# A change to a kernel

A Trainium2 kernel in raw Bass. Each change is traced through the code before it is run; then its result is given, and at the end why.

## The inputs

From the reference program:

~~~python
D_MODEL = 1024
BATCH = 1
SEQ = 256
DEPTH = 1
CTX_LEN = 256
GRID_W = 64
EPS = 1e-6
N_MOD = 9
D_FF = 2816
M_HEADS = 4
M_HD = 128
M_W = M_HEADS * M_HD
CONV_W = 3
CHUNK = 128
POOL_WINDOWS = (2, 4, 8, 16)
POOL_GROUPS = len(POOL_WINDOWS)
POOL_W = 512
POOL_GW = POOL_W // POOL_GROUPS
MIX_W = M_W + POOL_W
M_COLS = 3 * M_W + 4 * M_HEADS
IN_COLS = M_COLS + POOL_W
DEPTH_2 = 2
CHUNK_2 = 64
Q_BLOCK = 128
N_BRANCHES = 3
BRANCH_WIDTH = 512
SB_HEADS = 8
SB_HEAD_DIM = BRANCH_WIDTH // SB_HEADS
CONV_CHANNELS = BRANCH_WIDTH
CONV_WIDTH = 31
GLA_HEADS = 4
GLA_KEY_DIM = BRANCH_WIDTH // 2
GLA_VALUE_DIM = BRANCH_WIDTH
GLA_HEAD_K = GLA_KEY_DIM // GLA_HEADS
GLA_HEAD_V = GLA_VALUE_DIM // GLA_HEADS
GLA_GATE_RANK = 16
GLA_GATE_TAU = 16.0
NORM_EPS = 1e-6
IN_WIDTHS = (
    BRANCH_WIDTH, BRANCH_WIDTH, BRANCH_WIDTH,
    2 * CONV_CHANNELS,
    GLA_KEY_DIM, GLA_KEY_DIM, GLA_VALUE_DIM,
    GLA_VALUE_DIM,
    GLA_GATE_RANK,
    N_BRANCHES * D_MODEL,
)
def setup_inputs(seed=0):
    out = dict(first_inputs(seed))
    for name, value in second_inputs(seed + 1).items():
        if name != "x":
            out[name + "_2"] = value
    return out
def setup_inputs(seed=0):
    import zlib
    import numpy as np
    out = dict(_drawn_inputs(seed))
    spreads = {}
    factors = {'conv_b': 3.141,
     'i_bias': 6.059,
     'head_norm': 2.898,
     'conv_ln_b_2': 5.466,
     'gla_b_alpha_2': 8.0}
    for name, (base, spread) in spreads.items():
        noise = np.random.default_rng([zlib.crc32(name.encode()), seed]).standard_normal(out[name].shape)
        drawn = base * np.exp(spread * noise) if base else spread * noise
        out[name] = __import__('jax').numpy.asarray(drawn.astype(out[name].dtype))
    for name, factor in factors.items():
        out[name] = (out[name] * factor).astype(out[name].dtype)
    return out
~~~

## The kernel

This version passes the check below. Parts that the changes do not touch are left out, as marked.

~~~python
from contextlib import ExitStack
import numpy as np
import concourse.bass as bass
from concourse import mybir
F32 = mybir.dt.float32
F32R = mybir.dt.float32r
U16 = mybir.dt.uint16
ALU = mybir.AluOpType
ACT = mybir.ActivationFunctionType
AX = mybir.AxisListType.X
D, T, FF = 1024, 256, 2816
EPS = 1e-6
# ... lines 13 to 26 left out
NCOL = _at
# ... lines 28 to 66 left out
MODS = (0, 2, 1, 3, 6, 7, 8, 9, 4, 5, 12, 13, 10, 11, 14, 15, 16, 17)
# ... lines 68 to 80 left out
class Tables:
    def __init__(self, I):
        self.I = I
        self.units, self.subs, self.spent = [], [], []
        self.bank, self.uses, self.turn = {}, [0] * 8, 0
# ... lines 86 to 89 left out
        self.slot, self.due, self.before, self.holder = [], [], [], [None] * NSPL
# ... lines 91 to 105 left out
    def place(self):
# ... lines 107 to 109 left out
        if s in self.guard:
            kind, key, due, _ = self.guard.pop(s)
# ... lines 112 to 137 left out
        bank = self.dealt.get(key, bank)
        b = self.turn % 8 if bank is None else bank
        self.bank[key] = (b, self.uses[b])
# ... lines 141 to 164 left out
    def rows(self, src, n, chunk=None):
        w = src.shape[1]
        self.unit([(slice(0, n * w), n, src.rearrange("(k p) n -> p k n", p=128))], min(1024, n * w), max(1, n * w // 1024), chunk)
    def cols(self, w, c, width):
# ... lines 169 to 175 left out
    def mod(self, nb, bank=None):
# ... lines 177 to 193 left out
    def settle(self, bank=None):
# ... lines 195 to 241 left out
    def walk(self):
        I = self.I
# ... lines 244 to 340 left out
    def beside(self, g):
# ... lines 342 to 345 left out
        if g == 3:
            self.product(("v", "c"), 2, lambda: self.cols(w, 512, 512))
            self.product(("gin", "c"), 1, lambda: self.cols(w, 1536, 128))
        if g == 4:
            self.product(("u", "c"), 2, lambda: self.cols(w, 0, 512))
# ... lines 351 to 360 left out
    def latent(self):
        w = self.I["w_in"]
        self.product(("v", "x"), 2, lambda: self.cols(w, 512, 512))
        self.product(("og",), 2, lambda: self.cols(w, 1024, 512))
# ... lines 365 to 367 left out
        self.product(("gin", "x"), 1, lambda: self.cols(w, 1536, 128))
        self.product(("u", "x"), 2, lambda: self.cols(w, 0, 512))
        self.take("gi", "x")
        self.take("gf", "x")
        self.product(("pu",), 2, lambda: self.cols(w, 1552, 512))
# ... lines 373 to 395 left out
    def mixer(self, l):
        w = self.I["w_in_2"][l]
        put = lambda name, banks, c, width: self.product((name, l), banks, lambda: self.cols(w, c, width))
# ... lines 399 to 433 left out
        self.take("var", l, bank=turn(5))
# ... lines 435 to 449 left out
class Memory:
    def __init__(self, nc, stack, I, out):
        self.nc, self.I, self.out = nc, I, out
# ... lines 453 to 457 left out
        self.free = [sem(f"bank_free{i}") for i in range(8)]
        self.dve, self.act = sem("dve_step"), sem("act_step")
        self.pair_hi, self.xt_done = sem("pair_hi_done"), sem("xt_half_done")
        self.sil_done, self.sumsq, self.rstd, self.normed, self.x_new = (sem(n) for n in (
            "silu_done", "sumsq_done", "rstd_done", "normed_done", "x_half_new"))
        self.ld_cols, self.ld_ident, self.ld_x, self.ld_ctx, self.ld_sel = (sem(f"ld_{n}") for n in ("cols", "ident", "x", "ctx", "sel"))
# ... lines 464 to 485 left out
        self.eps_set, self.head_sum, self.head_root, self.conv_root = (sem(n) for n in ("eps_set", "head_sum", "head_root", "conv_root"))
# ... lines 487 to 496 left out
    def place(self):
# ... lines 498 to 508 left out
        self.cols, o = self.at(o, "cols", [128, NCOL + 3])
# ... lines 510 to 597 left out
        self.S, o = self.at(o, "S", [128, 8, 2, 129])
# ... lines 599 to 643 left out
    def place_mixer(self, o):
# ... lines 645 to 651 left out
        self.hst2, o = self.at(o, "hst2", [128, 4, 8])
        self.gv, o = self.at(o, "gv", [128, 2, 512])
        self.uC, o = self.at(o, "uC", [128, 4, 286])
# ... lines 655 to 668 left out
class Sync:
    def __init__(self, m, e):
        for u, sources in enumerate(m.t.units):
# ... lines 672 to 690 left out
            for part, n, src in sources:
# ... lines 692 to 695 left out
                e.dma_start(dst, src).then_inc(m.raw_in[u % NRAW], 16)
# ... lines 697 to 705 left out
class Pool:
    def __init__(self, m, e):
        self.m, self.e, self.t = m, e, m.t
        self.nstat, self.nsum, self.nfloor, self.nmean, self.nconv = 8, 16, 0, 0, 0
        I, t = m.I, m.t
        bias = lambda k: I["b_mod"][0:1, MODS[k] * 512:MODS[k] * 512 + 512]
        e.wait_ge(m.dve, 1)
        for k in range(2):
            e.dma_start(m.brow[0:2, k, :], bias(k).partition_broadcast(2)).then_inc(m.ld_bmod[k], 16)
        for k in range(2, 18):
# ... lines 716 to 719 left out
            if k == 12:
                e.dma_start(m.gb[:, :], I["gate_b"]).then_inc(m.ld_gate, 16)
                e.dma_start(m.wk[:, :, :], I["w_k"].rearrange("h d e -> d h e")).then_inc(m.ld_gate, 16)
                e.wait_ge(m.normed, 12)
# ... lines 724 to 743 left out
            if k < EARLY:
                e.dma_start(m.brow[0:2, k % 2, :], bias(k).partition_broadcast(2)).then_inc(m.ld_bmod[k % 2], 16)
            else:
# ... lines 747 to 749 left out
                e.dma_start(m.brow[0:1, k % 2, :], bias(k)).then_inc(m.ld_bmod[k % 2], 16)
# ... lines 751 to 764 left out
        for l in range(2):
            for j in range(3):
# ... lines 767 to 769 left out
                if j != 1:
                    floor = self.spread()
# ... lines 772 to 815 left out
    def rooted(self, o, mean, done):
# ... lines 817 to 819 left out
        e.tensor_tensor(o, mean, m.cols[:, NCOL:NCOL + mean.shape[-1]], ALU.pow).then_inc(done, 1)
# ... lines 821 to 824 left out
    def spread(self):
        m, e = self.m, self.e
        st, fl = self.stat(), self.stat()
        self.squared()
        self.squared()
        e.tensor_scalar(st[:, 2:4], st[:, 0:2], EPS, None, ALU.add).then_inc(m.mean_done, 1)
        self.rooted(st[:, 4:6], st[:, 2:4], m.pool_rstd)
        e.tensor_scalar(fl[:, 0:2], st[:, 0:2], 4 * EPS, 4 * EPS * EPS, ALU.mult, ALU.add).then_inc(m.floor_done, 1)
        self.nfloor += 1
        return fl
    def last(self, keys, res, renorm, late=False, floor=None):
        m, e = self.m, self.e
        st = [self.stat() for _ in range(2)]
# ... lines 838 to 841 left out
        for i in range(2):
# ... lines 843 to 846 left out
            e.tensor_scalar(st[i][:, 4:5], st[i][:, 1:2], st[i][:, 0:1], EPS / res ** 2 if floor is None else floor[:, i:i + 1],
# ... lines 848 to 851 left out
    def both(self, st, res, renorm):
        m = self.m
        for i in range(2):
            self.added(st[i], EPS / res ** 2)
# ... lines 856 to 858 left out
    def normalize(self):
        s = self.stat()
        self.added(s, EPS)
        self.rooted(s[:, 3:4], s[:, 4:5], self.m.pool_rstd)
class Tensor:
# ... lines 864 to 879 left out
    def evacuated(self, *key):
        b, n = self.t.bank[key]
        self.e.wait_ge(self.m.free[b], n + 1)
# ... lines 883 to 955 left out
    def turned(self, key, half, src):
        bank, full = self.bank(*key, half)
        for c in range(4):
            k = 4 * half + c
            ins = self.e.transpose(bank[:, c * 128:c * 128 + 128], src[:, k * 128:k * 128 + 128], self.m.ident[:, :])
        ins.then_inc(full, 1)
    def shape_z(self, key, i):
        m = self.m
        for half in range(2):
            self.nn += 1
            self.e.wait_ge(m.normed, self.nn)
# ... lines 967 to 982 left out
    def own(self, s, i):
        if s in (0, 2) and self.source[i]:
            self.evacuated(*self.source[i], s // 2)
        elif s in (0, 2):
            self.e.wait_ge(self.m.xt_done, self.ready[i] - (s == 0))
# ... lines 988 to 993 left out
        bank, full = self.bank("mod", nb)
# ... lines 995 to 1028 left out
        bank, full = self.bank("mod2", nb, 0)
# ... lines 1030 to 1035 left out
    def ffn(self, f, xT, shape, ahead, lead, tail, spots):
        m, e = self.m, self.e
        hTh, hTl = m.ffn[min(f, 2)][:2]
        self.product([("up", f, 0), ("up", f, 1)], xT, 2, 4, 2, 512, self.own, lead=lead, hooks={(0, spots[0]): lambda: shape(1)})
# ... lines 1040 to 1071 left out
    def first_block(self):
# ... lines 1073 to 1077 left out
        for half in range(2):
            for i in range(2):
                e.wait_ge(m.normed, 2 * i + half + 1)
# ... lines 1081 to 1098 left out
        self.own(2, 0)
        self.own(2, 1)
# ... lines 1101 to 1121 left out
        bank, full = self.bank("kt", i)
# ... lines 1123 to 1134 left out
    def beside(self, g):
# ... lines 1136 to 1140 left out
        if g == 3:
            self.product([("v", "c")], cT, 2, 4, 2, 512, lambda s, i: self.own(s, 2 + i))
# ... lines 1143 to 1161 left out
    def latent(self):
        m, e = self.m, self.e
        xT = (m.xTh, m.xTl)
        self.product([("v", "x"), ("og",)], xT, 2, 4, 2, 512, self.own, lead=6, hooks={(0, 5): lambda: self.shape_z(("sh1", 1), 1)})
# ... lines 1166 to 1189 left out
        bank, full = self.bank("TO", "x")
# ... lines 1191 to 1201 left out
        bank, full = self.bank("AO")
# ... lines 1203 to 1229 left out
        bank, full = self.bank("AV", k)
# ... lines 1231 to 1249 left out
    def mixer(self, l):
        m, e = self.m, self.e
        xT = (m.xTh, m.xTl)
        self.product([("gate0", l), ("gate5", l)], xT, 2, 4, 2, 512, self.own, lead=8,
# ... lines 1254 to 1265 left out
        bank, full = self.bank("la", l)
# ... lines 1267 to 1271 left out
        def values(p):
            b, _ = self.t.bank["bo", l, p // 2]
# ... lines 1274 to 1293 left out
        def scores(p):
# ... lines 1295 to 1298 left out
            for i, n in ((0, 256), (1, 128)):
                for x, (bank, _) in enumerate(pair):
# ... lines 1301 to 1366 left out
        self.product([("gate4", l)], xT, 2, 4, 2, 512, self.idle, between={0: lambda: averaged(1, "var")})
# ... lines 1368 to 1401 left out
class Scalar:
    def __init__(self, m, e):
# ... lines 1404 to 1407 left out
        e.dma_start(m.cols[:, 0:NCOL], m.I["cols"]).then_inc(m.ld_cols, 16)
# ... lines 1409 to 1416 left out
    def own(self):
        self.na += 1
        self.e.wait_ge(self.m.act, self.na)
    def fill(self):
# ... lines 1421 to 1441 left out
        elif q in t.paired:
            for k in range(8):
                a = t.gains[q][0] + k
                ins = e.activation(wh[:, k, :], raw[:, k, :], ACT.Copy, scale=m.cols[:, a:a + 1])
            ins.then_inc(m.whi_done, 1)
        else:
            a, n = t.gains[q]
            for k in range(n):
                c = slice(k * width // n, (k + 1) * width // n)
                ins = e.activation(wh[:, c], raw[:, c], ACT.Copy, scale=m.cols[:, a + k:a + k + 1])
# ... lines 1452 to 1460 left out
    def stream(self, nsub, lead=0, spot=1, before=None, then=None, between={}, each=None):
        if lead:
            ahead = self.used + self.pending
            self.force(ahead + min(lead, spot + 2))
            before()
            self.force(ahead + lead)
            if then:
                then()
            for _ in range(self.pending + lead):
                self.use()
            self.pending = 0
        for u in range(lead, nsub):
            self.force(self.used + 1)
            self.use()
            if u in between:
                between[u]()
            if each:
                each()
    def filled(self, *key):
        b, n = self.t.bank[key]
        self.e.wait_ge(self.m.full[b], n + 1)
        return self.m.psum[b], self.m.free[b]
    def evacuated(self, *key):
        b, n = self.t.bank[key]
        self.e.wait_ge(self.m.free[b], n + 1)
# ... lines 1486 to 1488 left out
    def hi(self, dst, src):
        self.n.pair += 1
        self.e.activation(dst, src, ACT.Copy).then_inc(self.m.pair_hi, 1)
    def square(self, ss, src, scale=1.0):
# ... lines 1493 to 1495 left out
        self.e.activation(self.m.junk[:, 0:src.shape[-1]], src, ACT.Square, scale=scale, accum_out=ss).then_inc(self.m.sumsq, 1)
    def shift(self, key, half, j, s, xTh, i):
        m, e = self.m, self.e
        sc, sh, k = m.gcol[:, j, s, :], m.modc[:, j, 0, s, :], 4 * half
        bank, free = self.filled(*key, half)
# ... lines 1501 to 1503 left out
        for c in range(4):
            ins = e.activation(full[:, c, :], bank[:, c * 128:c * 128 + 128], ACT.Identity,
                               scale=sc[:, k + c:k + c + 1], bias=sh[:, k + c:k + c + 1])
# ... lines 1507 to 1519 left out
    def gained(self, key, i):
        for half in range(2):
            bank, _ = self.filled(*key, half)
            self.hi(self.m.xTh[:, 4 * half:4 * half + 4, i * 128:i * 128 + 128], bank[:, :].rearrange("p (c n) -> p c n", c=4))
    def normalize(self, x, z, ready=None, loaded=None):
# ... lines 1525 to 1534 left out
        for half in range(2):
            c = slice(half * 512, half * 512 + 512)
            e.activation(z[:, c], x[:, c], ACT.Copy, scale=st[:, 3:4]).then_inc(m.normed, 1)
    def renormalize(self, x, z, ready, between):
# ... lines 1539 to 1546 left out
        for half in range(2):
            c = slice(half * 512, half * 512 + 512)
            e.activation(z[:, c], x[:, c], ACT.Copy, scale=st[:, 3:4]).then_inc(m.normed, 1)
# ... lines 1550 to 1563 left out
    def words(self, f, g):
        m, e = self.m, self.e
        hTh, _, words, _, _, turned = m.hidden(f)[:6]
# ... lines 1567 to 1573 left out
    def gate(self, f, g, sil, rs=None):
        m, e = self.m, self.e
        for i in range(2):
            bank, _ = self.filled("up", f, g, i)
            if g >= 2:
                self.evacuated("up", f, g - 2, i)
            e.activation(sil[:, 2 * (g % 2) + i, :], bank[:, 0:256], ACT.Silu, scale=1.0 if rs is None else rs[:, i:i + 1]).then_inc(m.sil_done, 1)
    def ffn(self, f, scaled, renorm, ahead, lead, tail, spot, fills):
# ... lines 1582 to 1589 left out
        def scales():
            nonlocal rs
            st, _ = self.stat(), self.stat()
# ... lines 1593 to 1597 left out
        self.stream(8, lead=lead, spot=spot, before=before, then=scales if scaled else None)
# ... lines 1599 to 1611 left out
    def last(self, nsub, keys, res, renorm, ahead, tail, fills, late=False, between={}):
        m, e = self.m, self.e
        pre, weighed, new, norm, shaped, new1, norm1 = FILLS[fills]
        st = [self.stat() for _ in range(2)]
        def weigh(half, i):
            bank, _ = self.filled(*keys[half][i])
# ... lines 1618 to 1652 left out
        bank, free = self.filled("up", f, g, 0)
# ... lines 1654 to 1658 left out
    def hide_rows(self, f, g):
        m, e = self.m, self.e
        hg = m.first[3]
        for i in range(2):
            bank, _ = self.filled("up", f, g, i)
# ... lines 1664 to 1676 left out
    def first_block(self):
# ... lines 1678 to 1680 left out
        e.activation(m.sct[:, :, 0:2], m.cols[:, CV["c"]:CV["c"] + 16].rearrange("p (k s) -> p k s", s=2), ACT.Silu).then_inc(m.c_silu, 1)
        e.wait_ge(m.ld_ctx, 16)
        st = [self.stat() for _ in range(2)]
# ... lines 1684 to 1686 left out
        for i in range(2):
            self.n.rstd += 1
            e.wait_ge(m.rstd, self.n.rstd)
            for half in range(2):
                c = slice(half * 512, half * 512 + 512)
                e.activation(m.zc[:, i, c], m.xc[:, i, c], ACT.Copy, scale=st[i][:, 3:4]).then_inc(m.normed, 1)
# ... lines 1693 to 1698 left out
        self.stream(8, between={5: lambda: self.hide("c", 0)})
# ... lines 1700 to 1708 left out
        st = [self.stat() for _ in range(2)]
        for u in range(2 * NG):
            self.force(self.used + 1)
            if u == NG - 1:
                for i in range(2):
                    bank, _ = self.filled("dn", "c", 0, 0, i)
# ... lines 1715 to 1718 left out
        def post(i):
            bank, _ = self.filled("dn", "c", 0, 1, i)
# ... lines 1721 to 1736 left out
    def log_gates(self, part, R):
# ... lines 1738 to 1742 left out
        self.own()
        e.activation(t1, t1, ACT.Exp, scale=-1.0).then_inc(m.act, 1)
        self.own()
        e.activation(t1, t1, ACT.Ln, bias=1.0).then_inc(m.lf_log, 1)
    def context_gates(self):
        m, e = self.m, self.e
        e.wait_ge(m.po_dve, 1)
        for c in range(2):
            cs = slice(c * 128, c * 128 + 128)
            ins = e.activation(m.Rc[:, 1, cs], m.Rc[:, 5, cs], ACT.Exp, bias=m.mst[:, 5 + c:6 + c])
# ... lines 1753 to 1758 left out
    def keys(self, tiles, kt):
        for n, i in enumerate(tiles):
            bank, free = self.filled("kt", i)
            self.e.activation(kt[:, n, :], bank[:, :], ACT.Copy, scale=float(128) ** -0.5).then_inc(free, 1)
# ... lines 1763 to 1778 left out
    def latent(self):
        m, e = self.m, self.e
        self.stream(8, lead=6, spot=5, before=lambda: self.shape(("sh1", 1), 1, 0, m.xTh))
# ... lines 1782 to 1788 left out
        self.stream(4, between={0: lambda: self.log_gates("x", m.Rx), 1: self.latent_conv, 3: self.decays})
# ... lines 1790 to 1793 left out
        for h in range(4):
            bank, _ = self.filled("qk", h)
# ... lines 1796 to 1807 left out
        for k in range(8):
            row = k // 4 * 32 + k % 4
            bank, _ = self.filled("E", k)
            if k >= 4:
                self.filled("AV", k - 4)
            for i in range(2):
                ins = e.activation(m.E[:, k % 4, i * 128:i * 128 + 128], bank[:, i * 128:i * 128 + 128], ACT.Exp, bias=m.Cx[:, i, row:row + 1])
# ... lines 1815 to 1827 left out
        for h in range(2):
            bank, _ = self.filled("ho", "ml", h)
            self.hi(m.xTh[:, 2 * h:2 * h + 2, :].rearrange("p c n -> p (c n)"), bank[:, :])
        self.force(self.used + 6)
    def attended(self, k):
        m, e = self.m, self.e
        bank, free = self.filled("AV", k)
        e.wait_ge(m.den_done, k + 1)
        for i in range(2):
            ins = e.activation(m.fullb[:, i, k * 128:k * 128 + 128], bank[:, i * 256:i * 256 + 128], ACT.Copy, scale=m.den[:, k, 2 + i:3 + i])
        ins.then_inc(free, 1)
    def decays(self):
# ... lines 1840 to 1844 left out
        e.activation(m.PO[:, 3, :], m.PO[:, 3, :], ACT.Exp, scale=-1.0)
        for c in range(2):
            cs = slice(c * 128, c * 128 + 128)
            e.activation(m.PO[:, 1, cs], cm[:, cs], ACT.Exp, scale=-1.0, bias=m.mst[:, 2 + c:3 + c])
            ins = e.activation(m.PO[:, 5, cs], w[:, cs], ACT.Exp, bias=m.mst[:, 7 + c:8 + c])
# ... lines 1850 to 1855 left out
    def mixer(self, l):
# ... lines 1857 to 1859 left out
        def evac(o, func, *key, scale=1.0, cols=slice(0, 512)):
            bank, free = self.filled(*key)
            e.activation(o, bank[:, cols], func, scale=scale).then_inc(free, 1)
        self.stream(8, lead=8, spot=7, before=before)
# ... lines 1864 to 1869 left out
            evac(m.sg[:, 2 * i:2 * i + 2, :].rearrange("p c n -> p (c n)"), ACT.Sigmoid, "cg", l, i)
        self.stream(4)
        for name, o, scale in (("sq", m.qT, 64.0 ** -0.5), ("sk", m.kT, 1.0)):
            self.stream(4)
            for i in range(2):
                evac(o[:, 2 * i:2 * i + 2, :].rearrange("p c n -> p (c n)"), ACT.Copy, name, l, i, scale=scale)
        self.stream(4)
        for i in range(2):
            evac(m.sv[:, i, :], ACT.Copy, "sv", l, i)
        self.stream(1)
        self.stream(2)
        evac(m.gq[:, :, :].rearrange("p c n -> p (c n)"), ACT.Copy, "gq", l, 0, scale=64.0 ** -0.5)
        self.stream(4)
        for i in range(2):
            e.wait_ge(m.gv_done, 2 * l + i + 1)
            evac(m.gr[:, i, 0:256], ACT.Silu, "gvr", l, i, cols=slice(256, 512))
        self.stream(2)
        for i in range(2):
            evac(m.gr[:, i, 256:512], ACT.Silu, "gr", l, i, cols=slice(0, 256))
        e.preload_act_table_set("natural_log_exp_and_others")
        l1 = m.l1[:, :, :].rearrange("p t n -> p (t n)")
        bank, _ = self.filled("la", l)
        e.activation(l1, bank[:, :], ACT.Abs).then_inc(m.act, 1)
        self.own()
        e.activation(l1, l1, ACT.Exp, scale=-1.0).then_inc(m.act, 1)
        self.own()
        e.activation(l1, l1, ACT.Ln, bias=1.0).then_inc(m.la_ln, 1)
        step = [0]
        def values(h):
            if h % 4 == 3:
                bank, _ = self.filled("bo", l, h // 4)
                hp = h // 2
                self.hi(m.bT[0][0][:, hp - 1:hp + 1, :].rearrange("p c n -> p (c n)"), bank[:, :])
        def sticks(h):
            e.wait_ge(m.stick_mm, 8 * l + h + 1)
            b, n = self.t.bank["sc", l, h]
            e.activation(m.ex[:, h % 3, :], m.psum[b][:, 0:384], ACT.Exp).then_inc(m.free[b], 1)
        def scores(h):
            bank, _ = self.filled("sc", l, h)
            x = m.ex[:, h % 3, :]
            if h in (5, 6):
                self.filled("bo", l, 0)
            elif h >= 3:
                e.wait_ge(m.value_mm, 2 * l + 1 + (h == 7))
            e.activation(x, bank[:, 0:384], ACT.Abs).then_inc(m.act, 1)
            self.own()
            e.activation(x, x, ACT.Exp, scale=-1.0).then_inc(m.act, 1)
            self.own()
            e.activation(x, x, ACT.Ln, bias=1.0).then_inc(m.ln_done, 1)
        def each():
            n = step[0]
            step[0] += 1
            if 2 <= n < 10:
                values(n - 2)
            if 1 <= n < 9:
                sticks(n - 1)
            if n < 8:
                scores(n)
        def keys():
            for i in range(2):
                bank, _ = self.filled("gk", l, i)
                e.activation(m.gk[:, i, :], bank[:, 0:256], ACT.Copy).then_inc(m.gk_done, 1)
        def opens(c):
            for i in range(2):
                evac(m.gate[:, c, i, :], ACT.Copy, f"gate{c}", l, i)
        self.stream(4, between={3: keys}, each=each)
        bank, free = self.filled("ch", l)
        e.activation(m.lam[:, :], bank[:, 0:8], ACT.Exp).then_inc(free, 1)
        e.wait_ge(m.la_done, l + 1)
        evac(l1, ACT.Exp, "gt", l)
        self.stream(4, between={3: lambda: opens(1)}, each=each)
        H, M = (m.z[:, i, :].rearrange("p (t n) -> p t n", t=2) for i in range(2))
        def reads():
            for i in range(2):
                for x in range(2):
                    bank, free = self.filled("go", l, i, x)
                    o = H[:, i, :].rearrange("p (a b n) -> p a b n", a=2, b=2)[:, :, x, :]
                    e.activation(o, bank[:, 0:256].rearrange("p (a n) -> p a n", a=2), ACT.Copy).then_inc(free, 1)
            self.evacuated("go", l, 1, 1)
            e.activation(M, H, ACT.Square).then_inc(m.hsq_done, 1)
# ... lines 1950 to 1962 stand in the diff
        root(m.hst2[:, 2, :], m.hst2[:, 1, :], m.hst2[:, 0, :], 1.0 / 128, m.head_root)
        def squares():
            self.evacuated("mu", l)
            e.activation(m.sg[:, :, :], y, ACT.Square).then_inc(m.cvs_done, 1)
        def heads():
            for h in range(2):
                bank, _ = self.filled("ho", l, h)
                self.hi(m.bT[2][0][:, 2 * h:2 * h + 2, :].rearrange("p c n -> p (c n)"), bank[:, :])
        self.stream(4, between={1: squares, 2: heads})
        opens(3)
        def opened(c):
            if c in (3, 4):
                self.evacuated(f"gate{c}", l, 1)
# ... lines 1976 to 1983 stand in the diff
        for c in OPENED[4:]:
            opened(c)
        self.force(self.used + 4)
        for c in range(4):
            a = CV["lng"] + 4 * l + c
            b = CV["lnb"] + 4 * l + c
            e.wait_ge(m.cvn_done, 4 * l + c + 1)
            e.activation(y[:, c, :], y[:, c, :], ACT.Silu, scale=m.cols[:, a:a + 1], bias=m.cols[:, b:b + 1]).then_inc(m.act, 1)
            self.own()
            self.hi(m.bT[1][0][:, c, :], y[:, c, :])
            if c == 1:
                self.force(self.used + 5)
        def merge(half):
            if half:
                self.force(self.used + 4)
            for i in range(2):
                bank, _ = self.filled("mg", l, i, half)
                self.hi(m.xTh[:, 4 * half:4 * half + 4, i * 128:i * 128 + 128], bank[:, :].rearrange("p (c n) -> p c n", c=4))
            self.limit = len(self.t.subs)
        for g in (0, 2, 1):
            for half in range(2):
                self.stream(2, between={1: lambda: merge(0)} if g == 1 and half else {})
        self.limit = self.t.first["wo2", l, 0] + 5
        self.last(4, [[("wo2", l, half, i) for i in range(2)] for half in range(2)], 1.0, False, lambda: self.gained(("sh", 3 + 2 * l, 0), 0), TAIL, "wo2", late=True,
                  between={0: lambda: merge(1)})
class Vector:
    def __init__(self, m, e):
        self.m, self.e, self.t, self.n = m, e, m.t, Halves()
        self.limit = len(m.t.subs)
        self.lq = self.used = self.nv = self.nmod = self.nopen = self.pending = self.nscale = self.npool = 0
        self.first_block()
        for l in range(2):
            gp = [m.gp[:, 0, :]] * 2
            self.ffn(2 + 2 * l, True, gp, True, lambda: self.gained(("shm", l, 0), 0), LEAD, TAIL, 5, "mixer", loaded=16 * (3 * l + 1))
            self.mixer(l, gp)
            self.ffn(3 + 2 * l, True, gp, False, (lambda: self.gained(("sh", 4, 0), 0)) if l == 0 else None, LEAD, TAIL, 5, "ffn",
                     loaded=16 * (3 * l + 3))
    def step(self):
        self.nv += 1
        return self.nv
    def own(self):
        self.e.wait_ge(self.m.dve, self.step())
    def fill(self):
        m, e, t = self.m, self.e, self.t
        q = self.lq
        u, j, width = t.subs[q]
        e.wait_ge(m.whi_done, q + 1)
        wh, wl, raw = m.wh[t.slot[q]][:, 0:width], m.wl[t.slot[q]][:, 0:width], m.raw[:, u % NRAW, j * width:(j + 1) * width]
        if q in t.paired:
            wh, raw = (v.rearrange("p (k n) -> p k n", k=8) for v in (wh, raw))
            wh, wl, raw = wh[:, :, 0:64], wh[:, :, 64:128], raw[:, :, 0:64]
        if t.gains[q] is None:
            e.tensor_tensor(wl, raw, wh.bitcast(F32), ALU.subtract).then_inc(m.wlo_done, 1)
        elif q in t.paired:
            for k in range(8):
                a = t.gains[q][0] + k
                ins = e.scalar_tensor_tensor(out=wl[:, k, :], in0=raw[:, k, :], scalar=m.cols[:, a:a + 1], in1=wh[:, k, :].bitcast(F32),
                                             op0=ALU.mult, op1=ALU.subtract)
            ins.then_inc(m.wlo_done, 1)
        else:
            a, n = t.gains[q]
            for k in range(n):
                c = slice(k * width // n, (k + 1) * width // n)
                ins = e.scalar_tensor_tensor(out=wl[:, c], in0=raw[:, c], scalar=m.cols[:, a + k:a + k + 1], in1=wh[:, c].bitcast(F32),
                                             op0=ALU.mult, op1=ALU.subtract)
            ins.then_inc(m.wlo_done, 1)
        if q in t.part:
            n, kh, k = t.part[q]
            self.mod_part(n, kh, k)
            self.mod_part(n, kh, k + 1)
        self.lq += 1
    def force(self, n):
        while self.lq < n:
            self.fill()
    def use(self):
        self.used += 1
        while self.lq < self.limit and self.t.due[self.lq] <= self.used:
            self.fill()
    def stream(self, nsub, lead=0, spot=1, before=None, then=None, between={}, each=None):
        if lead:
            ahead = self.used + self.pending
            self.force(ahead + min(lead, spot + 2))
            before()
            self.force(ahead + lead)
            if then:
                then()
            for _ in range(self.pending + lead):
                self.use()
            self.pending = 0
        for u in range(lead, nsub):
            self.force(self.used + 1)
            self.use()
            if u in between:
                between[u]()
            if each:
                each()
    def filled(self, *key):
        b, n = self.t.bank[key]
        self.e.wait_ge(self.m.full[b], n + 1)
        return self.m.psum[b], self.m.free[b]
    def evacuated(self, *key):
        b, n = self.t.bank[key]
        self.e.wait_ge(self.m.free[b], n + 1)
    def held(self, *key):
        b, _ = self.t.bank[key]
# ... lines 2089 to 2095 left out
    def lo(self, dst, src, hi):
        self.n.pair += 1
        self.e.wait_ge(self.m.pair_hi, self.n.pair)
        return self.e.tensor_tensor(dst, src, hi.bitcast(F32), ALU.subtract)
    def rsqrt(self, y, h, u, done, pause=None):
# ... lines 2101 to 2103 left out
        self.own()
        e.tensor_scalar(y.bitcast(I32), y.bitcast(I32), -1.0, float(0x5f3759df - 2 ** 22 - 2 ** 31), ALU.mult, ALU.add).then_inc(m.dve, 1)
        for n in range(3):
            self.own()
            if y.shape[-1] == 1:
                e.scalar_tensor_tensor(out=u, in0=y, scalar=h, in1=y, op0=ALU.mult, op1=ALU.mult).then_inc(m.dve, 1)
            else:
                e.tensor_tensor(u, y, y, ALU.mult).then_inc(m.dve, 1)
                self.own()
                e.tensor_tensor(u, u, h, ALU.mult).then_inc(m.dve, 1)
            self.own()
            ins = e.scalar_tensor_tensor(out=y, in0=u, scalar=-1.5, in1=y, op0=ALU.add, op1=ALU.mult)
            ins.then_inc(m.dve if n < 2 or done is None else done, 1)
            if n == 0 and pause:
                pause()
        if done is None:
            self.own()
    def normalize(self):
# ... lines 2122 to 2124 left out
        e.tensor_scalar(st[:, 0:1], st[:, 0:1], D * EPS, None, ALU.add).then_inc(m.dve, 1)
# ... lines 2126 to 2129 left out
        self.own()
# ... lines 2131 to 2134 left out
        bank, free = self.filled(*key, half)
# ... lines 2136 to 2166 left out
        bank, free = self.filled("mod", nb)
# ... lines 2168 to 2170 left out
    def mod_part(self, n, kh, k):
# ... lines 2172 to 2182 left out
        src = m.brow[:, n % 2, :] if kh == k == 0 else row
        ins = e.scalar_tensor_tensor(out=row, in0=m.raw[:, u % NRAW, k * 512:k * 512 + 512], scalar=m.sct[:, 4 * kh + k, 0:1], in1=src,
# ... lines 2185 to 2190 left out
    def summed(self, n):
# ... lines 2192 to 2199 left out
        bank, free = self.filled("mod2", nb, 0)
        if kind == 0:
            ins = e.tensor_copy(m.modc[:, j, 0, 0, cs], bank[:, 0:4])
        elif kind == 1:
            a = CV["np1"] + 8 * j + half * 4
            ins = e.scalar_tensor_tensor(out=m.gcol[:, j, 0, cs], in0=bank[:, 0:4], scalar=1.0, in1=m.cols[:, a:a + 4], op0=ALU.add, op1=ALU.mult)
# ... lines 2206 to 2209 left out
    def settle(self):
# ... lines 2211 to 2216 left out
        if kind < 2:
            bank, free = self.filled("mod2", nb, 0)
            cs = slice(half * 4, half * 4 + 4)
            for s in range(2):
                src = bank[:, s:8:2]
                if kind == 0:
                    ins = e.tensor_copy(m.modc[:, j, 0, s, cs], src)
                else:
                    a = CV["np1"] + 8 * j + half * 4
                    ins = e.scalar_tensor_tensor(out=m.gcol[:, j, s, cs], in0=src, scalar=1.0, in1=m.cols[:, a:a + 4], op0=ALU.add, op1=ALU.mult)
# ... lines 2227 to 2234 left out
    def words(self, f, g):
        m, e = self.m, self.e
        hTh, hTl, words, _, _, turned = m.hidden(f)[:6]
# ... lines 2238 to 2254 left out
    def ffn(self, f, scaled, gp, renorm, ahead, lead, tail, spot, fills, loaded=None):
        m, e = self.m, self.e
        _, _, _, htok, _, _, sil = m.ffn[min(f, 2)]
# ... lines 2258 to 2262 left out
        self.stream(8, lead=lead, spot=spot, before=before)
# ... lines 2264 to 2278 left out
    def post(self, x, z, st, res, floor):
# ... lines 2280 to 2282 left out
        self.own()
# ... lines 2284 to 2287 left out
    def last(self, nsub, keys, gp, renorm, ahead, tail, fills, late=False, loaded=None, between={}):
        m, e = self.m, self.e
        pre, weighed, new, norm, shaped, new1, norm1 = FILLS[fills]
        st = [self.stat() for _ in range(2)]
# ... lines 2292 to 2344 left out
        bank, free = self.filled("up", f, g, 1)
# ... lines 2346 to 2361 left out
    def first_block(self):
# ... lines 2363 to 2365 left out
        e.memset(m.cols[:, NCOL:NCOL + 2], -0.5).then_inc(m.dve, 1)
        e.memset(m.cols[:, NCOL + 2:NCOL + 3], EPS).then_inc(m.eps_set, 1)
        for _ in range(3):
# ... lines 2369 to 2384 left out
        self.stream(8, between={5: lambda: self.hide("c", 0)})
# ... lines 2386 to 2397 left out
        st, floor = [self.stat() for _ in range(2)], [0, 0]
        def weigh(half, i):
# ... lines 2400 to 2403 left out
            if half == 0:
                e.tensor_scalar(st[i][:, 0:1], st[i][:, 0:1], D * EPS, None, ALU.add).then_inc(m.dve, 1)
# ... lines 2406 to 2439 left out
    def biased(self, part, R):
# ... lines 2441 to 2444 left out
        for n, name, col in ((0, "gf", 1), (3, "gi", 0)):
            src, free = self.filled(name, part)
            e.tensor_scalar(R[fw, n, :], src[fw, 0:256], m.gb[fw, col:col + 1], None, ALU.add)
            e.tensor_scalar(R[bw, n, :], src[bw, 0:256][:, ::-1], m.gb[bw, col:col + 1], None, ALU.add).then_inc(free, 1)
    def logged(self, part, R, count):
# ... lines 2450 to 2452 left out
        self.own()
    def run(self, part, R, c0, done=None):
# ... lines 2455 to 2463 left out
        self.own()
        for c in range(2):
# ... lines 2466 to 2468 left out
            self.own()
            e.tensor_scalar(m.mst[:, 5 + k:6 + k], cm[:, e0:e1], -1.0, None, ALU.mult).then_inc(m.dve, 1)
            self.step()
            e.tensor_tensor(m.mst[:, k + 1:k + 2], b[:, e0:e1], cm[:, e0:e1], ALU.add).then_inc(done if done and c else m.dve, 1)
            if not (done and c):
                self.own()
    def conv1(self, uP, u):
# ... lines 2476 to 2478 left out
        for h in range(4):
            uh = u[:, h, :]
            c0, c1, c2 = (m.cols[:, CV["cw1"] + 4 * j + h:CV["cw1"] + 4 * j + h + 1] for j in range(3))
            cb = m.cols[:, CV["cb1"] + h:CV["cb1"] + h + 1]
            e.tensor_scalar(uh, uP[:, h, 1:257], c1, cb, ALU.mult, ALU.add).then_inc(m.dve, 1)
            self.own()
            e.scalar_tensor_tensor(out=uh, in0=uP[:, h, 0:256], scalar=c0, in1=uh, op0=ALU.mult, op1=ALU.add).then_inc(m.dve, 1)
            self.own()
# ... lines 2487 to 2495 left out
        bank, free = self.filled("gin", name, 0)
        self.e.tensor_copy(g16[:, :], bank[:, 0:256]).then_inc(free, 1)
    def beside(self, g):
# ... lines 2499 to 2503 left out
        if g == 3:
# ... lines 2505 to 2511 left out
            for _ in range(3):
# ... lines 2513 to 2541 left out
    def latent(self):
        m, e = self.m, self.e
        self.stream(8, lead=6, spot=5, before=lambda: self.shape(("sh1", 1), 1, 0, (m.xTh, m.xTl)))
# ... lines 2545 to 2551 left out
        self.stream(4, between={2: lambda: self.biased("x", m.Rx)})
        self.stream(4, between={0: lambda: self.conv1(m.uPx, m.u), 1: self.latent_gates, 3: self.latent_out})
# ... lines 2554 to 2567 left out
        bank, free = self.filled("TO", "x")
# ... lines 2569 to 2585 left out
        bank, free = self.filled("AO")
# ... lines 2587 to 2603 left out
        def pooled(n):
            bank, free = self.filled("pool", n)
            for g in range(2):
                s = CV["ps"] + 2 * n + g
                ins = e.tensor_scalar(m.yT[:, n, g * 256:g * 256 + 256], bank[:, g * 256:g * 256 + 256], m.cols[:, s:s + 1], None, ALU.mult)
# ... lines 2609 to 2648 left out
    def attended(self, k):
        m, e = self.m, self.e
        d, h, dn = k // 4, k % 4, m.den[:, k, :]
        bank, free = self.filled("AV", k)
        sums = bank[:, 128:512:256]
        e.scalar_tensor_tensor(out=dn[:, 0:2], in0=sums, scalar=-1.0, in1=m.Cx[:, 2:4, d * 32 + h], op0=ALU.mult, op1=ALU.max).then_inc(m.dve, 1)
        self.own()
        e.tensor_tensor(dn[:, 0:2], sums, dn[:, 0:2], ALU.max).then_inc(m.dve, 1)
        self.own()
# ... lines 2658 to 2661 left out
        self.own()
        self.evacuated("AV", k - 4)
        for i in range(2):
            hh, src = m.fullb[:, i, h * 128:h * 128 + 128], bank[:, i * 256:i * 256 + 128]
            ins = e.scalar_tensor_tensor(out=hh, in0=src, scalar=dn[:, 2 + i:3 + i], in1=hh, op0=ALU.mult, op1=ALU.add)
        ins.then_inc(free, 1)
    def head_rms(self, M, st, count):
        m, e = self.m, self.e
        e.wait_ge(m.hsq_done, count)
        if M is not None:
            e.tensor_reduce(st[:, 0, :].rearrange("p (t h) -> p t h", h=4), M.rearrange("p t (h n) -> p t h n", h=4), AX, ALU.add).then_inc(m.dve, 1)
            self.own()
        e.tensor_scalar(st[:, 1, :], st[:, 0, :], 0.5 / 128, 0.5 * EPS, ALU.mult, ALU.add).then_inc(m.dve, 1)
        self.own()
# ... lines 2676 to 2689 left out
    def mixer(self, l, gp):
# ... lines 2691 to 2694 left out
        def tap():
# ... lines 2696 to 2698 left out
            for c in range(4):
                a = CV["cw2"] + 124 * l + 4 * j + c
                b = CV["cb2"] + 4 * l + c
                w_ = m.cols[:, a:a + 1]
                if j == 0:
                    e.tensor_scalar(y[:, c, :], m.uC[:, c, 0:256], w_, m.cols[:, b:b + 1], ALU.mult, ALU.add).then_inc(m.dve, 1)
                    prior[c] = self.step()
                else:
                    e.wait_ge(m.dve, prior[c])
                    ins = e.scalar_tensor_tensor(out=y[:, c, :], in0=m.uC[:, c, j:j + 256], scalar=w_, in1=y[:, c, :], op0=ALU.mult, op1=ALU.add)
# ... lines 2709 to 2713 left out
        self.stream(8, lead=8, spot=7, before=lambda: self.gained(("shm", l, 1), 1))
        self.filled("gate5", l, 1)
        e.memset(m.uC[:, :, 0:30], 0.0)
        self.stream(4)
        self.stream(4)
        for i in range(2):
            self.evacuated("cg", l, i)
            bank, free = self.filled("ca", l, i)
            e.tensor_tensor(m.uC[:, 2 * i:2 * i + 2, 30:286], m.sg[:, 2 * i:2 * i + 2, :],
                            bank[:, :].rearrange("p (c n) -> p c n", c=2), ALU.mult).then_inc(free, 1)
        self.evacuated("ca", l, 1)
        def several(n):
            for _ in range(n):
                tap()
        self.stream(4, each=tap)
        self.stream(4, each=lambda: several(2))
        several(1)
        self.stream(4, each=tap)
        self.stream(1)
        bank, free = self.filled("lr", l, 0)
        e.tensor_copy(m.lr[0:96, :], bank[0:96, 0:256]).then_inc(free, 1)
        self.stream(2)
        self.stream(4)
        for i in range(2):
            bank, _ = self.filled("gvr", l, i)
            e.tensor_copy(m.gv[:, i, 256:512], bank[:, 0:256]).then_inc(m.gv_done, 1)
        self.stream(2)
        step = [0]
        def values(h):
            if h % 4 == 3:
                bank, free = self.held("bo", l, h // 4)
                hp = h // 2
                o = [t[:, hp - 1:hp + 1, :].rearrange("p c n -> p (c n)") for t in m.bT[0]]
                self.lo(o[1], bank[:, :], o[0]).then_inc(free, 1)
        def scores(h):
            bank, free = self.held("sc", l, h)
            e.wait_ge(m.ln_done, 8 * l + h + 1)
            if h >= 2:
                e.wait_ge(m.stick_mm, 8 * l + h - 1)
            e.scalar_tensor_tensor(out=m.spl[:, h % 2, :], in0=bank[:, 0:384], scalar=0.0, in1=m.ex[:, h % 3, :],
                                   op0=ALU.max, op1=ALU.add).then_inc(m.spl_done, 1)
        def each():
            n = step[0]
            step[0] += 1
            several((0, 2, 2, 2, 2, 2, 0, 0, 2, 2, 0, 0)[n])
            if 2 <= n < 10:
                values(n - 2)
            if n < 8:
                scores(n)
        bank, free = self.held("la", l)
        lav = m.la[:, :, :].rearrange("p t n -> p (t n)")
        e.wait_ge(m.la_ln, l + 1)
        e.scalar_tensor_tensor(out=lav, in0=bank[:, :], scalar=0.0, in1=m.l1[:, :, :].rearrange("p t n -> p (t n)"),
                               op0=ALU.min, op1=ALU.subtract).then_inc(free, 1)
        self.evacuated("la", l)
        e.tensor_scalar(lav, lav, 1.0 / 16, None, ALU.mult).then_inc(m.la_done, 1)
        def keys():
            for i in range(2):
                bank, free = self.held("gk", l, i)
                e.wait_ge(m.gk_done, 2 * l + i + 1)
                e.tensor_copy(m.gv[:, i, 0:256], bank[:, 256:512]).then_inc(free, 1)
        self.stream(4, between={3: keys}, each=each)
        self.evacuated("gt", l)
        e.tensor_tensor(m.gk[:, :, :], m.gk[:, :, :], m.l1[:, :, :], ALU.mult).then_inc(m.kd_done, 1)
        self.evacuated("gr", l, 1)
        for i in range(2):
            e.tensor_tensor(m.gr[:, i, :], m.gr[:, i, :], m.gn[:, :], ALU.mult).then_inc(m.dve, 1)
            self.step()
        def chunk(c):
            if c == 0:
                self.evacuated("ch", l)
            bank, free = self.filled("gs", l, c % 2)
            if c == 3:
                self.evacuated("gs", l, 0)
            elif c:
                e.wait_ge(m.state_done, 2 * l + c)
            for p in range(2):
                for x in range(2):
                    r = slice(64 * x, 64 * x + 64)
                    o, src = m.Sg[r, p, c, :], bank[r, c // 2 * 256 + p * 128:c // 2 * 256 + p * 128 + 128]
                    if c == 0:
                        ins = e.tensor_copy(o, src)
                    else:
                        ins = e.scalar_tensor_tensor(out=o, in0=m.Sg[r, p, c - 1, :], scalar=m.lam[r, p * 4 + c:p * 4 + c + 1], in1=src,
                                                     op0=ALU.mult, op1=ALU.add)
            ins.then_inc(free if c >= 2 else m.state_done, 1)
        def chunks(*cs):
            for c in cs:
                chunk(c)
        H, M = (m.z[:, i, :].rearrange("p (t n) -> p t n", t=2) for i in range(2))
        self.stream(4, between={2: lambda: chunks(0, 1), 3: lambda: chunks(2, 3)}, each=each)
# ... lines 2805 to 2814 stand in the diff
            for c in range(4):
                ins = e.tensor_tensor(y[:, c, :], y[:, c, :], bank[:, 0:256], ALU.subtract)
            ins.then_inc(free, 1)
# ... lines 2818 to 2828 stand in the diff
            for i in range(2):
                bank, free = self.held("mg", l, i, half)
                d = slice(4 * half, 4 * half + 4), slice(i * 128, i * 128 + 128)
                self.lo(m.xTl[:, d[0], d[1]], bank[:, :].rearrange("p (c n) -> p c n", c=4), m.xTh[:, d[0], d[1]]).then_inc(free, 1)
            self.limit = len(self.t.subs)
        for g in (0, 2, 1):
            if g == 2:
                for c in range(4):
                    self.lo(m.bT[1][1][:, c, :], y[:, c, :], m.bT[1][0][:, c, :]).then_inc(m.bt_done, 1)
            for half in range(2):
                self.stream(2, between={1: lambda: merge(0)} if g == 1 and half else {})
                for i in range(2):
                    c = 2 * g + half
                    o, gg = m.mg[:, i, half * 512:half * 512 + 512], m.gate[:, c, i, :]
                    bank, free = self.filled("br", l, g, half, i)
                    e.wait_ge(m.open_done, 12 * l + 2 * OPENED.index(c) + i + 1)
                    if g == 0:
                        e.tensor_tensor(o, gg, bank[:, :], ALU.mult).then_inc(free, 1)
                    else:
                        e.tensor_tensor(m.tm[:, i, :], gg, bank[:, :], ALU.mult).then_inc(m.dve, 1)
                        self.own()
                        e.tensor_tensor(o, o, m.tm[:, i, :], ALU.add).then_inc(free, 1)
        self.limit = self.t.first["wo2", l, 0] + 5
        self.last(4, [[("wo2", l, half, i) for i in range(2)] for half in range(2)], gp, False,
                  lambda: self.gained(("sh", 3 + 2 * l, 0), 0), TAIL, "wo2", late=True, loaded=16 * (3 * l + 2),
                  between={0: lambda: merge(1)})
def build(nc, ins, out):
    with ExitStack() as stack:
        m = Memory(nc, stack, ins, out)
        block = stack.enter_context(nc.Block())
        @block.sync
        def _(e):
            Sync(m, e)
        @block.gpsimd
        def _(e):
            Pool(m, e)
        @block.scalar
        def _(e):
            Scalar(m, e)
        @block.vector
        def _(e):
            Vector(m, e)
        @block.tensor
        def _(e):
            Tensor(m, e)
def layout(inputs):
    g = {k: np.ascontiguousarray(v) for k, v in inputs.items()}
    a = {"x": g["x"][0], "ctx": g["ctx"][0], "w_mod": g["w_mod"][0], "b_mod": g["b_mod"], "ffn_w_in": g["ffn_w_in"][0],
         "ffn_w_out": g["ffn_w_out"][0], "w_in": g["w_in"][0], "w_out": g["w_out"][0], "w_q": g["w_q"][0], "w_k": g["w_k"][0],
         "pool_w": g["pool_w"][0], "norm_post": g["norm_post"][0], "norm_post_2": g["norm_post_2"], "head_norm": g["head_norm"],
         "gla_norm_g_2": g["gla_norm_g_2"], "gla_w_alpha_2": g["gla_w_alpha_2"], "gla_b_alpha_2": g["gla_b_alpha_2"]}
    for k in ("ffn1_w_gate_2", "ffn1_w_up_2", "ffn1_w_down_2", "ffn2_w_gate_2", "ffn2_w_up_2", "ffn2_w_down_2", "w_in_2", "w_branch_2", "w_out_2"):
        a[k] = g[k]
    col = lambda v: v.reshape(-1, 128).T
    cc = np.stack([g["c"].reshape(8, 128), g["c_ctx"].reshape(8, 128)], 1).reshape(16, 128).T
    a["cols"] = np.concatenate([cc, col(g["norm_pre"]), col(g["norm_pre_2"]), col(g["conv_w"]), col(g["conv_b"]), col(g["pool_scale"]),
                                col(g["conv_w_2"]), col(g["conv_b_2"]), col(g["conv_ln_g_2"]), col(g["conv_ln_b_2"])], 1)
    gb = np.zeros((64, 2), g["i_bias"].dtype)
    for n, k in enumerate(("i_bias", "f_bias")):
        for d in range(2):
            gb[32 * d:32 * d + 4, n] = g[k][0, d]
    a["gate_b"] = gb
    a.update(constants())
    return {k: np.ascontiguousarray(v) for k, v in a.items()}
def kernel(**inputs):
    import concourse.bacc as _bacc
    from concourse.bass_utils import run_bass_kernel_spmd as _run
    nc = _bacc.Bacc("TRN2", target_bir_lowering=False, num_devices=1)
    arrays, ins = {}, {}
    for name, a in layout(inputs).items():
        arrays[f"in_{name}"] = a
        ins[name] = nc.dram_tensor(f"in_{name}", a.shape, mybir.dt.from_np(a.dtype), kind="ExternalInput").ap()
    out = nc.dram_tensor("out_0", (T, D), F32, kind="ExternalOutput").ap()
    build(nc, ins, out)
    r = _run(nc, [arrays], core_ids=[0])
    return r.results[0]["out_0"].reshape(1, T, D)
~~~

## The check

Each version is built for the chip and then run in the instruction-level simulator with its race detector on. The run must end, and the outputs must be finite and agree with the reference within bounds. A version can fail by a data race, a semaphore race, a deadlock, NaN or inf, wrong values, a read of memory that it has not written, or a refusal by the build. The simulator fills memory that was never written with NaN and refuses most reads of bytes that still belong to an earlier tile.

## Change 1, to the kernel above

~~~diff
--- before.py
+++ after.py
@@ -1950,13 +1950,9 @@
         self.stream(4, between={1: reads}, each=each)
         opens(2)
         y = m.junk[:, :].rearrange("p (c n) -> p c n", c=4)
-        def root(o, log, src, scale, done, free=None):
-            ins = e.activation(log, src, ACT.Ln, scale=scale, bias=m.cols[:, NCOL + 2:NCOL + 3])
-            ins.then_inc(*((free, 1) if free else (m.act, 1)))
-            if free:
-                self.evacuated("var", l)
-            else:
-                self.own()
+        def root(o, log, src, scale, done):
+            e.activation(log, src, ACT.Ln, scale=scale, bias=m.cols[:, NCOL + 2:NCOL + 3]).then_inc(m.act, 1)
+            self.own()
             e.activation(o, log, ACT.Exp, scale=-0.5).then_inc(done, 1)
         e.wait_ge(m.eps_set, 1)
         e.wait_ge(m.head_sum, l + 1)
@@ -1976,8 +1972,8 @@
             for i in range(2):
                 e.activation(m.gate[:, c, i, :], m.gate[:, c, i, :], ACT.Sigmoid).then_inc(m.open_done, 1)
         def first():
-            bank, free = self.filled("var", l)
-            root(m.uC[:, 1, 0:256], m.uC[:, 0, 0:256], bank[:, 0:256], 1.0, m.conv_root, free)
+            bank, _ = self.filled("var", l)
+            root(m.uC[:, 1, 0:256], m.uC[:, 0, 0:256], bank[:, 0:256], 1.0, m.conv_root)
             opened(OPENED[0])
         self.stream(4, between={0: first, **{n: lambda n=n: opened(OPENED[n]) for n in range(1, 4)}})
         opens(4)
@@ -2805,10 +2801,23 @@
         def head_sums():
             e.wait_ge(m.hsq_done, 2 + l)
             e.tensor_reduce(m.hst2[:, 0, :].rearrange("p (t h) -> p t h", h=4), M.rearrange("p t (h n) -> p t h n", h=4), AX, ALU.add).then_inc(m.head_sum, 1)
+            e.wait_ge(m.head_sum, l + 1)
         self.stream(4, between={3: head_sums}, each=each)
         while taps:
             tap()
+        def refine(y, u, h, done=None):
+            e.tensor_tensor(u, y, y, ALU.mult).then_inc(m.dve, 1)
+            self.own()
+            e.tensor_tensor(u, u, h, ALU.mult).then_inc(m.dve, 1)
+            self.own()
+            e.scalar_tensor_tensor(out=y, in0=u, scalar=1.5, in1=y, op0=ALU.add, op1=ALU.mult).then_inc(done or m.dve, 1)
+            if not done:
+                self.own()
+        h = m.hst2[:, 3, :]
+        e.tensor_scalar(h, m.hst2[:, 0, :], -0.5 / 128, -0.5 * EPS, ALU.mult, ALU.add).then_inc(m.dve, 1)
+        self.own()
         e.wait_ge(m.head_root, l + 1)
+        refine(m.hst2[:, 2, :], m.hst2[:, 1, :], h)
         self.head_gate(M, H, m.gr, m.hst2)
         def centred():
             bank, free = self.filled("mu", l)
@@ -2818,11 +2827,16 @@
         self.stream(4, between={0: centred})
         self.head_split(l, m.bT[2])
         n4 = m.uC[:, :, 0:256]
+        def spread():
+            bank, free = self.filled("var", l)
+            e.wait_ge(m.conv_root, l + 1)
+            e.tensor_scalar(n4[:, 2, :], bank[:, 0:256], -0.5, -0.5 * EPS, ALU.mult, ALU.add).then_inc(free, 1)
+            self.evacuated("var", l)
+            refine(n4[:, 1, :], n4[:, 3, :], n4[:, 2, :])
         def normed():
-            e.wait_ge(m.conv_root, l + 1)
             for c in range(4):
                 e.tensor_tensor(y[:, c, :], y[:, c, :], n4[:, 1, :], ALU.mult).then_inc(m.cvn_done, 1)
-        self.stream(4, between={1: normed})
+        self.stream(4, between={0: spread, 1: normed})
         def merge(half):
             if half:
                 self.force(self.used + 4)
~~~

### Trace

1. The diff, hunk by hunk.
- Scalar `root`: the `free` argument is dropped. The Ln always increments `m.act`, followed by `self.own()`.
- Scalar `first`: calls `root` without `free`. It touches the "var" bank, `uC[:,0]`, `uC[:,1]` and `conv_root`.
- Vector `head_sums`: adds a wait on `head_sum` at `l + 1`.
- Vector: adds `refine`, and `h = m.hst2[:, 3, :]` computed from `hst2[:, 0, :]`. A refine over `hst2[:,2]`, with `hst2[:,1]` as scratch, follows the `head_root` wait.
- Vector: adds `spread` at between 0 of the last 4-sub stream. It reads the "var" bank, writes `uC[:,2]`, `uC[:,3]` and `uC[:,1]`, and increments the bank's free semaphore. `normed` loses its `conv_root` wait.

2. Scalar step counts. The Ln does `.then_inc(m.act, 1)` and `own()` does `self.na += 1`, then waits. Two roots per layer give two increments and two steps. The later Silu loop does one increment and one `own()` per `c`. Before the change the "var" Ln used `free` and took no step, so both sides grow by one together. The Exp reads `log` only after the Ln is complete, which ScalarE needs for a read after write. The printed lines show no wait on `m.act` by another engine.

3. The "var" free count. Does the bank still get exactly one increment per use? The Scalar one is gone. `spread` adds `e.tensor_scalar(n4[:, 2, :], bank[:, 0:256], ...).then_inc(free, 1)`, run once per layer. The total is one as before, so `evacuated("var", l)`, which waits for `n + 1`, and any later use of the bank are met.

4. Can Tensor overwrite the bank while Scalar still reads it, now that Vector frees it? The chain is: Ln reads, `m.act`, Scalar waits, Exp, `conv_root`, Vector `e.wait_ge(m.conv_root, l + 1)`, Vector reads, free. Both reads precede the free increment. The PSUM page of the Trainium skill says two engines on one bank and quadrant collide even when both only read. Here Vector's read starts only after `conv_root`, which the Exp posts after the Ln has completed. No overlap is possible.

5. Values of `conv_root`: one increment per layer, to 1 for l=0 and 2 for l=1. The waits are for 1 and 2. `normed` runs at between 1, after `spread` at between 0 of the same stream, so its dropped wait is covered by program order. The data it needs is covered by the final `own()` in `refine`.

6. Deadlock. Vector now blocks at between 0 instead of between 1. Does Tensor need a fill that Vector has not done? Tensor makes "var" in `between={0: lambda: averaged(1, "var")}` of the gate4 product. Scalar's `first` already blocks on `filled("var", l)` at between 0, after `force(used+1)` and `use()`. Vector's `stream`, `force` and `use` are the same code over the same `t.due`, so at between 0 it has made the low halves of as many subs as Scalar has made high halves. Tensor therefore has sub 0 complete. The "var" input comes from `squares` in Scalar's preceding stream, which needs `evacuated("mu", l)`. That is given by Vector's `centred`, in the stream before `spread`. Scalar's route to `conv_root` is the Ln, `own()` and the Exp, none waiting on Vector beyond that point. No cycle is visible. The body of `averaged` is left out.

7. Vector's own step count. `refine` without `done`: first product, increment and own; second product, increment and own; `scalar_tensor_tensor` with `done or m.dve`, increment and own. That is three and three. The `h` line is one and one. In `spread` the first operation signals `free`, and `self.evacuated("var", l)` waits for it before `refine` reads `n4[:, 2, :]`. The wait is for n+1, and the (n+2)th increment needs a later filling of the bank, which needs this free. It is met only by this increment. `nv` stays matched, so `prior[c]` in the taps of l=1 stays correct too.

8. Same-engine read after write on hst2. `tensor_reduce` writes `hst2[:,0]` and posts `head_sum`; the added wait at `l + 1` precedes `h`. The VectorE page warns that DRAIN does not make such a read safe, and the wait supplies the order. `head_sum` rises once per layer, so values 1 and 2 agree with Scalar's waits. Scalar's Ln may read `hst2[:,0]` while Vector reads it; two SBUF reads do not conflict.

9. Scratch at `hst2[:,1]`. Scalar writes its log there and its Exp reads it, then posts `head_root`. Vector waits `head_root` before `refine` overwrites [:,1] and updates [:,2]. The allocation is `[128, 4, 8]`, so index 3 is in bounds. `h` is written before any read. Vector writes [:,3] while Scalar touches only rows 0, 1 and 2. In l=1 Scalar writes [:,1] after `head_sum` 2, which Vector posts after its l=0 refine has been waited for. `head_gate`'s body is left out; it is given the same `hst2`, and the result stays in row 2.

10. Rows 2 and 3 of uC. Does anything still need them? The readers are the 31 taps. The count is 4, 8, 1 and 4, making 17, and the `each` table (0,2,2,2,2,2,0,0,2,2,0,0) adds 14, making 31. `while taps: tap()` closes any remainder before `head_gate`. The taps run on Vector, and many `own()` waits stand between the last one and `spread`. Scalar writes only rows 0 and 1. Row 2 is written before it is read as `h`; row 3 is written as `u` before it is read. For l=1 the memset and the products into `30:286` rewrite uC on Vector after the l=0 `normed`. Whether another buffer overlays uC lies in placement lines left out; the kernel already uses rows 0 and 1 as scratch at this point.

11. Arithmetic. With x = mean + EPS, `h = -0.5/128 * sum - 0.5*EPS = -0.5x`. Then u = y²h and y becomes (u + 1.5)·y = y(1.5 − 0.5xy²), the Newton step with the right sign. For "var", Scalar's scale is 1.0 with bias EPS, and `h` is `-0.5*var - 0.5*EPS`: consistent. The result stays positive and becomes more accurate.

12. Operand legality. `spread` has one PSUM input, fp32 output in SBUF and immediate scalars. The refine operations have two SBUF inputs, all starting at partition 0, so the quadrant rule is satisfied. Shapes are [128,8] and [128,256] throughout. The scalars `EPS` and 1.5 are plain floats.

13. Names. `refine`'s parameters `y`, `u` and `h` shadow the outer ones only inside it. The outer `h` is assigned in `mixer`, while `values(h)` and `scores(h)` take their own parameter. The outer `y` remains the conv buffer used in `normed`. `n4` is defined before `spread`. `l` is fixed during each call.

14. Weighing. No fault was found. The riskiest new access is Vector's read of the "var" bank together with the moved free increment. It is closed by `e.wait_ge(m.conv_root, l + 1)` ahead of it, with `self.own()` between Scalar's Ln and Exp. The residual risk lies in the left-out placement and `head_gate` lines. The forecast is a pass.

Verdict before the run: it passes the check (chance of passing: 92 in 100).

### Result

The version passed the check. It also gave the right result on a Trainium2 chip.

## Why change 1 passed

A near version failed with a data race:

~~~text
PsumBankConflict: PSUM bank conflict (core 0): DVE READ(bank2) and the earlier Activation READ(bank2) both use PSUM bank 2, partitions 0-31, and nothing orders them: the earlier instruction is Activation instruction #933 and engine DVE is only synchronized with Activation instructions through #932.
Prior Instruction I-3657 : ACT Activation wait:S[bank_full2]>=35 out=[dt.float32@uC_204_set:[[1144, 128], [1, 256]]] in=[dt.float32@bank2_set:[[512, 128], [1, 256]], dt.float32@cols_62_set+382:[[383, 128], [1, 1]], 1, 0] func=ActivationFunctionType.Ln  update:S[act_step]++1
[cut]
~~~

From that version to this one:

~~~diff
--- before.py
+++ after.py
@@ -2830,8 +2830,8 @@
         def spread():
             bank, free = self.filled("var", l)
-            e.tensor_scalar(n4[:, 2, :], bank[:, 0:256], -0.5, -0.5 * EPS, ALU.mult, ALU.add).then_inc(m.dve, 1)
-            self.own()
             e.wait_ge(m.conv_root, l + 1)
-            refine(n4[:, 1, :], n4[:, 3, :], n4[:, 2, :], free)
+            e.tensor_scalar(n4[:, 2, :], bank[:, 0:256], -0.5, -0.5 * EPS, ALU.mult, ALU.add).then_inc(free, 1)
+            self.evacuated("var", l)
+            refine(n4[:, 1, :], n4[:, 3, :], n4[:, 2, :])
         def normed():
             for c in range(4):
~~~

The easiest place to break is the "var" bank, which both engines now read. ScalarE's Ln reads `bank[:, 0:256]`, and VectorE's `spread` reads the same columns. `filled("var", l)` orders each reader only behind TensorE's fill, not behind the other reader.

The near version issued VectorE's `tensor_scalar` straight after `filled`, with `e.wait_ge(m.conv_root, l + 1)` only below it. Its message names this pair: DVE READ(bank2) against Activation #933, I-3657, the Ln that writes `uC_204_set` and updates `act_step`. DVE was synchronized only through Activation #932.

The passing version puts the `conv_root` wait above the read. On ScalarE the Ln increments `m.act`, `self.own()` waits for it, and only then does the Exp run and post `conv_root`. So the wait at 1 for l=0, or 2 for l=1, proves the Ln complete. Two reads collide as well: the message says so, and the Trainium skill's PSUM page states it for two engines on one bank and quadrant.

The free increment now sits on VectorE's read, the later of the two, so it covers both readers. It is still one per use, and `self.evacuated("var", l)` also makes `n4[:, 2, :]` complete before `refine` reads it.

The trace in hindsight. Step 4 decided it: it quoted `e.wait_ge(m.conv_root, l + 1)` ahead of VectorE's read and noted that read against read also collides. Step 14 named the same access as the riskiest. The counts hold on recount: 17 + 14 = 31 taps, one free increment per use of "var", and three increments with three waits in a `refine` without `done`. 

Step 6 left the body of `averaged` unseen, and steps 9, 10 and 14 left `head_gate` and the placement of `uC` open. The simulator pass settles those doubts for the simulator run: no deadlock, no race, right values. The right result on the chip is a separate observation and does not by itself prove the ordering.

To carry over. When a second engine gains a read of a PSUM bank, check that a semaphore posted after the first engine's read has completed is waited on before the new read, even though both only read, and that the bank's free increment sits on the later reader.
